# A change to a kernel

A Trainium2 kernel in raw Bass. Each change is traced through the code before it is run; then its result is given, and at the end why.

## The inputs

From the reference program:

~~~python
D_MODEL = 1024
BATCH = 1
SEQ = 256
DEPTH = 4
DEC_BATCH = 1
DEC_SEQ = 1024
PAST_LEN = 512
GRID_W = 64
N_MIXERS = 3
N_A = (DEPTH + 2) // 3
N_B = (DEPTH + 1) // 3
N_C = DEPTH // 3
BRANCH = D_MODEL
HEAD_DIM = 64
N_HEADS = BRANCH // HEAD_DIM
KV_HEADS = 4
GROUPS = N_HEADS // KV_HEADS
MLA_Q_LORA = 384
MLA_KV_LORA = 256
MLA_NOPE = 64
MLA_ROPE = 32
MLA_V = HEAD_DIM
WINDOW = 128
Q_BLOCK = 128
ROPE_THETA = 10000.0
EPS = 1e-6
NEG_INF = -1e30
MLA_IN = MLA_Q_LORA + MLA_KV_LORA + MLA_ROPE + BRANCH
GQA_IN = N_HEADS * HEAD_DIM + 2 * KV_HEADS * HEAD_DIM + BRANCH
kernel_name = "hybrid_diffusion_prefix_mla_gqa_swa_step"
F32 = jnp.float32
_drawn_inputs = setup_inputs
def setup_inputs(seed: int = 0) -> dict:
    key = jax.random.key(seed)
    ks = jax.random.split(key, 26)
    nrm = jax.random.normal
    D = D_MODEL
    return {
        "x_prompt": nrm(ks[0], (BATCH, SEQ, D), F32),
        "x_sample": nrm(ks[1], (DEC_BATCH, DEC_SEQ, D), F32),
        "cache_mla_ckv": nrm(ks[2], (DEC_BATCH, N_A, PAST_LEN, MLA_KV_LORA), F32),
        "cache_mla_kpe": nrm(ks[3], (DEC_BATCH, N_A, PAST_LEN, MLA_ROPE), F32),
        "cache_gqa_k": nrm(ks[4], (DEC_BATCH, N_B, PAST_LEN, KV_HEADS, HEAD_DIM), F32),
        "cache_gqa_v": nrm(ks[5], (DEC_BATCH, N_B, PAST_LEN, KV_HEADS, HEAD_DIM), F32),
        "cache_swa_k": nrm(ks[6], (DEC_BATCH, N_C, PAST_LEN, KV_HEADS, HEAD_DIM), F32),
        "cache_swa_v": nrm(ks[7], (DEC_BATCH, N_C, PAST_LEN, KV_HEADS, HEAD_DIM), F32),
        "c": nrm(ks[8], (DEC_BATCH, D), F32),
        "c_ctx": nrm(ks[9], (D,), F32),
        "norm_g": 1.0 + 0.1 * nrm(ks[10], (DEPTH, D), F32),
        "w_ada": 0.5 * D ** -0.5 * nrm(ks[11], (DEPTH, D, 3 * D), F32),
        "b_ada": 0.01 * nrm(ks[12], (DEPTH, 3 * D), F32),
        "w_out": BRANCH ** -0.5 * nrm(ks[13], (DEPTH, BRANCH, D), F32),
        "mla_w_in": D ** -0.5 * nrm(ks[14], (N_A, D, MLA_IN), F32),
        "mla_q_norm": 1.0 + 0.1 * nrm(ks[15], (N_A, MLA_Q_LORA), F32),
        "mla_w_uq": MLA_Q_LORA ** -0.5 * nrm(ks[16], (N_A, MLA_Q_LORA, N_HEADS * (MLA_NOPE + MLA_ROPE)), F32),
        "mla_kv_norm": 1.0 + 0.1 * nrm(ks[17], (N_A, MLA_KV_LORA), F32),
        "mla_w_ukv": MLA_KV_LORA ** -0.5 * nrm(ks[18], (N_A, MLA_KV_LORA, N_HEADS * (MLA_NOPE + MLA_V)), F32),
        "gqa_w_in": D ** -0.5 * nrm(ks[19], (N_B, D, GQA_IN), F32),
        "gqa_q_norm": 1.0 + 0.1 * nrm(ks[20], (N_B, HEAD_DIM), F32),
        "gqa_k_norm": 1.0 + 0.1 * nrm(ks[21], (N_B, HEAD_DIM), F32),
        "swa_w_in": D ** -0.5 * nrm(ks[22], (N_C, D, GQA_IN), F32),
        "swa_sink": nrm(ks[23], (N_C, N_HEADS), F32),
        "final_norm_g": 1.0 + 0.1 * nrm(ks[24], (D,), F32),
    }
def setup_inputs(seed=0):
    import zlib
    import numpy as np
    out = dict(_drawn_inputs(seed))
    spreads = {}
    factors = {'cache_mla_ckv': 8.0,
     'cache_mla_kpe': 8.0,
     'cache_gqa_k': 8.0,
     'cache_gqa_v': 8.0,
     'cache_swa_k': 6.772,
     'cache_swa_v': 5.69,
     'b_ada': 4.088,
     'mla_q_norm': 8.0,
     'gqa_q_norm': 8.0,
     'swa_sink': 8.0}
    for name, (base, spread) in spreads.items():
        noise = np.random.default_rng([zlib.crc32(name.encode()), seed]).standard_normal(out[name].shape)
        drawn = base * np.exp(spread * noise) if base else spread * noise
        out[name] = __import__('jax').numpy.asarray(drawn.astype(out[name].dtype))
    for name, factor in factors.items():
        out[name] = (out[name] * factor).astype(out[name].dtype)
    return out
~~~

## The kernel

This version passes the check below. Parts that the changes do not touch are left out, as marked.

~~~python
from contextlib import ExitStack
import numpy as np
import concourse.bass as bass
from concourse import mybir
ALU = mybir.AluOpType
ACT = mybir.ActivationFunctionType
AX = mybir.AxisListType
F32 = mybir.dt.float32
F16 = mybir.dt.float16
P = 128
BANK = 512
D = 1024
KD = D // P
LAT, CTX, PAST = 1024, 256, 512
TOK = LAT + CTX
KEYS = PAST + TOK
NKT = KEYS // P
HEADS, KVH, HD = 16, 4, 64
QLORA, KVLORA, ROPE = 384, 256, 32
MLA_QK = HD + ROPE
# ... lines 21 to 24 left out
MAX_UNIT = 16.0
# ... lines 26 to 33 left out
        self.base = 0
    def done(self, n):
        self.base += n
def above_zero(value):
    return not isinstance(value, int) or value > 0
def peeled(eng, n, body):
    body(0, True, n == 1)
    if n > 3:
        with eng.Fori(1, n - 1) as i:
            body(i, False, False)
    else:
        for i in range(1, n - 1):
            body(i, False, False)
    if n > 1:
        body(n - 1, False, True)
def at(i, n=1):
    return slice(i, i + n) if isinstance(i, int) else bass.ds(i, n)
class Program:
    def __init__(self, nc, I, O):
        self.nc, self.I, self.O = nc, I, O
# ... lines 54 to 56 left out
        sb = lambda name, shape, dt: self.top.enter_context(nc.sbuf_tensor(name, shape, dt))
# ... lines 58 to 65 left out
        self.par = sb("params", [P, DEPTH * KD + KD + DEPTH * 24 + 2 * 3 + 2 * 2 + 4 + 16], F32)
        self.sc = sb("silu_c", [P, KD, 2], F32)
        self.ada = sb("ada", [P, 2, 24, 2], F32)
# ... lines 69 to 88 left out
        sb = lambda name, shape, dt: stack.enter_context(self.nc.sbuf_tensor(f"{name}_{n}", shape, dt))
# ... lines 90 to 127 left out
    def start(self, nxt, CK, cache):
        nc, I, S = self.nc, self.I, self.sem
        stack, sb, bank = self.phase()
# ... lines 131 to 134 left out
        s_row, s_ev = S("ada_row"), S("ada_row_taken")
# ... lines 136 to 144 left out
        own = sb("ada_w", [P, 2, 3, KD, P], F32)
# ... lines 146 to 165 left out
        NC = len(TOK_CHUNKS)
        parts = [(c, k) for c in range(NC) for k in range(KD)]
# ... lines 168 to 172 left out
        with nc.Block() as block:
# ... lines 174 to 195 left out
            def _(act):
# ... lines 197 to 218 left out
                for n in range(NC * KD):
                    k, cols, made, gain, shift = place(n)
# ... lines 221 to 282 left out
            def _(dve):
# ... lines 284 to 304 left out
                def product(n):
                    k, cols, made, gain, shift = place(n)
# ... lines 307 to 309 left out
                def low(n):
                    k, cols, made, gain, shift = place(n)
# ... lines 312 to 381 left out
    def out_norm(self, layer, nxt=(), kind=None, CK=None, cache=None):
        nc, I, S = self.nc, self.I, self.sem
        final = kind is None
        stack, sb, bank = self.phase()
# ... lines 386 to 398 left out
        s_whi, s_wlo, s_z, s_ev = S("w_hi"), S("w_lo"), S("z_ready"), S("z_taken")
# ... lines 400 to 405 left out
        NC = len(TOK_CHUNKS)
        done, bank_of, last_in = (0, KD), [], {}
# ... lines 408 to 690 left out
    def project(self, T, KT, weights, rhs, chunks, ring_n, groups, slots, nxt, v_weights=None, begun=False):
        nc = self.nc
        N = chunks[-1][0] + chunks[-1][1]
        stack, sb, bank = self.phase()
        S = self.sem
# ... lines 696 to 726 left out
        s_whi, s_wlo, s_z, s_ev = S("w_hi"), S("w_lo"), S("z_ready"), S("z_taken")
# ... lines 728 to 745 left out
        turn = 0
        for g in groups:
            g["last"] = g["tiles"][-1]
            for t in g["tiles"]:
                owner[t] = g
            if "gate" in g:
                slot = g["last"] % ring_n
# ... lines 753 to 759 left out
            turn = g["s3"] = max(turn, g["s2b"] + (1 if nrm or rope else 0))
# ... lines 761 to 766 left out
                cum["add"] += len(g["tiles"]) - 1
# ... lines 768 to 1007 left out
        s_zn.done(sum(1 for g in posts if g.get("norm") and g.get("rope")))
# ... lines 1009 to 1016 left out
    def values(self, KT, W, lhs, first_kt, cache, new_v, kind, Q, K, pro=None):
        nc = self.nc
        stack, sb, bank = self.phase()
        S = self.sem
# ... lines 1021 to 1042 left out
        with nc.Block() as block:
# ... lines 1044 to 1064 left out
            def _(act):
# ... lines 1066 to 1072 left out
                for n in range(made):
                    kt = first_kt + n
# ... lines 1075 to 1088 left out
            def _(dve):
# ... lines 1090 to 1096 left out
                for n in range(made):
                    kt = first_kt + n
# ... lines 1099 to 1135 left out
    def middle(self, layer_n, CQ, CK, Q, K, pro):
        nc, I = self.nc, self.I
        stack, sb, bank = self.phase()
        S = self.sem
        ROPES, NOPES, KEYT = 4, 8, 8
        SLOTS, DEPTH_W, LANDING, BATCH = 5, 4, 4, 5
        uq, uk, uv = I["mla_uq"][layer_n], I["mla_uk"][layer_n], I["mla_uv"][layer_n]
        QK_, KK_ = QLORA // P, KVLORA // P
# ... lines 1144 to 1160 left out
        units = [(t, kind, j, c0, n) for t, (kind, j) in enumerate(tiles) for c0, n in columns_of[kind]]
# ... lines 1162 to 1173 left out
        for w, t in enumerate(weighted):
            kind, j = tiles[t]
            src = {"rope": uq[j % 12], "nope": uq[(4 + j) % 12], "key": uk[j]}[kind]
            nk = KK_ if kind == "key" else QK_
            after = done_with[weighted[w - DEPTH_W]] if w >= DEPTH_W else 0
            turn = weighted[w - DEPTH_W] + 1 if w >= DEPTH_W else -1
# ... lines 1180 to 1215 left out
        s_whi, s_wlo, s_z, s_ev = S("w_hi"), S("w_lo"), S("z_ready"), S("z_taken")
# ... lines 1217 to 1248 left out
        with nc.Block() as block:
            @block.sync
            def _(sp):
                def load(n):
                    if above_zero(n - LANDING + 1):
                        sp.wait_ge(s_wlo.h, s_wlo.base + n - LANDING + 1)
                    _, _, src, _, nk, _, _ = pieces[n]
# ... lines 1256 to 1292 left out
            def _(act):
                pro["act_first"](act)
                def split_hi(n):
                    _, _, _, dst, nk, after, _ = pieces[n]
# ... lines 1297 to 1301 left out
                for t in range(-1, NT):
# ... lines 1303 to 1309 left out
                    for u in of_tile[t]:
# ... lines 1311 to 1324 left out
                        elif kind == "value":
                            act.activation(staged[batch_of(j) % 2][:, :, 0, j % BATCH], src.rearrange("p (h d) -> p h d", d=HD),
                                           ACT.Copy, scale=1.0 / W_SCALE).then_inc(s_hi.h, 1)
# ... lines 1328 to 1341 left out
            def _(dve):
                pro["dve_first"](dve)
                def split_lo(n):
                    _, _, _, dst, nk, after, _ = pieces[n]
# ... lines 1346 to 1350 left out
                for t in range(-1, NT):
# ... lines 1352 to 1356 left out
                    for u in of_tile[t]:
# ... lines 1358 to 1362 left out
                        if kind == "value":
                            out = staged[batch_of(j) % 2][:, :, :, j % BATCH]
                            dve.scalar_tensor_tensor(out[:, :, 1], src.rearrange("p (h d) -> p h d", d=HD), 1.0 / W_SCALE,
                                                     out[:, :, 0], ALU.mult, ALU.subtract).then_inc(s_lo.h, 1)
# ... lines 1367 to 1379 left out
                    if t in turns_cos:
# ... lines 1381 to 1383 left out
                        dve.wait_ge(s_ev.h, s_ev.base + evicted[done_with[2 * g + 1]])
                        dve.tensor_tensor(ob[:, 0], z[:, 2 * g], self.cos[:], ALU.mult)
                        dve.tensor_tensor(ob[:, 1], z[:, 2 * g + 1], self.cos[:], ALU.mult).then_inc(s_d.h, 1)
                    if t in turns_sin:
# ... lines 1388 to 1391 left out
                        dve.tensor_tensor(y, z[:, 2 * g], self.sin[:], ALU.mult).then_inc(s_d.h, 1)
                    if t in turns_sum:
# ... lines 1394 to 1396 left out
                        dve.tensor_tensor(ob[:, 1], ob[:, 1], y, ALU.add).then_inc(s_st2.h, 1)
# ... lines 1398 to 1400 left out
            def _(pool):
                self.wait_gates(pool)
                pool.memset(K[MLA_QK:MLA_QK + 1, :, 1, :], MAX_UNIT).then_inc(s_row.h, 1)
# ... lines 1404 to 1407 left out
            def _(pe):
                for u, (t, kind, j, c0, n) in enumerate(units):
# ... lines 1410 to 1415 left out
                    if u >= 3:
                        if units[u - 3][1] == "rope":
                            pe.wait_ge(s_ev.h, s_ev.base + evicted[u - 2])
                        else:
                            pe.wait_ge(s_lo.h, s_lo.base + split[u - 2])
                    for h0 in range(0, n, BANK):
                        hn = min(BANK, n - h0)
                        cols = slice(c0 + h0, c0 + h0 + hn)
# ... lines 1424 to 1448 left out
    def wait_gates(self, eng):
        for sem, stored in self.gates_out:
            eng.wait_ge(sem.h, stored)
# ... lines 1452 to 1459 left out
        for dst, src in moves:
# ... lines 1461 to 1464 left out
        for dst, src in ((Q[:, h % 3, 0], q), (Q[0:HD, h % 3, 1], q[0:HD])):
# ... lines 1466 to 1469 left out
        for dst, src in ((K[0:HD, kv % 2, 0], k[0:HD]), (K[HD:P, kv % 2, 0], k[0:HD]), (K[0:HD, kv % 2, 1], k[HD:P])):
            sp.dma_start(dst, src).then_inc(s_lk.h, 16)
    def attention(self, kind, Q, K, ada_layer, nxt, make_values, v_home=None, o_home=None):
        nc = self.nc
        S = self.sem
        stack, sb, bank = self.phase()
        mla, swa = kind == 0, kind == 2
        scale = (MLA_QK if mla else HD) ** -0.5
        mrow = MLA_QK if mla else HD
        wide = 3 * P + KD * 32
        VC = 2 * HD + 1
        if v_home is None:
            V = sb("v_lo_hi_one", [P, 2, NKT, VC + 1], F16)
# ... lines 1483 to 1489 stand in the diff
            rows = self.cos[:, 0:3 * P]
            sc32 = self.cos[:, 3 * P:3 * P + KD * 32].rearrange("p (k m) -> p k m", k=KD)
            A = self.ada[:, ada_layer % 2]
            ada_bias = self.par[:, self.off_b + 24 * ada_layer:self.off_b + 24 * (ada_layer + 1)]
        if swa:
            sink = self.par[:, self.par.shape[1] - 16:]
            es32 = sb("exp_sink", [P, 3, 3, 4], F32)
            sink_raw = sb("sink_raw", [P, HEADS], F32)
# ... lines 1498 to 1501 left out
        units = [(0, 512), (512, 512), (LAT, CTX)]
# ... lines 1503 to 1525 left out
        NS = len(steps)
        last_of = {u: max(j for j, s in enumerate(steps) if s[0] == u) for u in range(3)}
        def maxima_of(u):
            q0, nq = units[u]
            found = []
            for t in range(nq // P):
                if u == 2:
                    found.append(("max", u, t, 0, PAST + LAT, CTX, []))
                elif not swa:
                    found += [("max", u, t, c, c * 512, 512, []) for c in range(3)]
                else:
                    i = q0 // P + t
                    lo, hi = max(i - 1, 0), min(i + 1, LAT // P - 1)
                    masks = ([(0, 1)] if lo == i - 1 else []) + ([((hi - lo) * P, 0)] if hi == i + 1 else [])
                    found += [("max", u, t, 0, 0, PAST, []), ("max", u, t, 1, PAST + lo * P, (hi - lo + 1) * P, masks)]
            return found
        first_of = {u: min(j for j, s in enumerate(steps) if s[0] == u) for u in range(3)}
# ... lines 1543 to 1560 stand in the diff
                made = [(0, e) for e in own[j]] + [(1, e) for e in ahead[j]]
                if j in out_step[b]:
                    made.append((0, ("out", out_step[b][j])))
# ... lines 1564 to 1570 stand in the diff
        ring = [(b, n) for b in range(2) for n in range(len(stream[b]))]
        ring += [None] * (-len(ring) % R)
        place = {bn: n for n, bn in enumerate(ring) if bn}
        before_all = [e for step in ahead for e in step]
# ... lines 1575 to 1577 left out
        def items(b, j, last):
            if last and b == 1:
                return [n for n in at_step[b][j] if stream[b][n][0] == 0 and stream[b][n][1][0] != "out"]
            return at_step[b][j]
        def entry_bank(i, b, n):
            if isinstance(i, int) and i < 0:
                return MB[sum(d for d, e in stream[b][:n]) % 2]
# ... lines 1585 to 1593 stand in the diff
                return so_far(p + P2, on_pool) - so_far(P2 - 1, on_pool)
            return sum(((q % NS) in pooled) == on_pool for q in range(p + 1))
        def wait_lo(eng, i, p):
            on_pool = (p % P2) % NS in pooled
            s = s_pp if on_pool else s_pl
            eng.wait_ge(s.h, s.base + i * so_far(P2 - 1, on_pool) + so_far(p, on_pool))
# ... lines 1600 to 1603 left out
        s_row, s_sc, s_p32, s_ph, s_pl, s_av = (S("ones_beside_v"), S("scores"), S("p_f32"), S("p_hi"), S("p_lo"), S("pv"))
        s_me, s_red, s_m4, s_neg, s_mr = S("max_entry"), S("max_part"), S("max_row"), S("neg_max"), S("m_in_q")
        s_ev, s_den, s_rd, s_on = S("o_taken"), S("den_sink"), S("rden"), S("o_normed")
        s_tr, s_og, s_oh, s_ol = S("o_turned"), S("o_gated"), S("o_hi"), S("o_lo")
        s_es, s_raw = S("exp_sink"), S("sink_raw")
# ... lines 1609 to 1617 left out
        def wait_head(pe, pair, b):
            h = pair * 2 + b
            if mla:
                pe.wait_ge(s_ld[b].h, s_ld[b].base + pair * 64 + 96)
            else:
# ... lines 1623 to 1633 stand in the diff
            sp.dma_start(V[:, b, :, 0:HD], src[:, 1]).then_inc(s_lv[b].h, 16)
        def load_ada(sp, group, b):
            if ada:
                src = self.I["w_ada"][at(group + ada_layer * KD), :, :, b * (KD // 2):(b + 1) * (KD // 2)]
                sp.dma_start(aw[:, b], src.rearrange("a p r k m -> (a p) r k m")).then_inc(s_la[b].h, 16)
        def load_gate(sp, tile):
            sp.dma_start(G[:], self.GS[at(tile)].rearrange("a p n -> (a p) n")).then_inc(s_lg.h, 16)
# ... lines 1641 to 1653 left out
        def take_ada(dve, mb, group):
            out = A[:, at(group * 3, 3), :]
            dve.tensor_tensor(out, mb[:, 0:6].rearrange("p (r c) -> p r c", r=3),
                              ada_bias[:, at(group * 3, 3)].unsqueeze(2).to_broadcast([P, 3, 2]), ALU.add
                              ).then_inc(s_at.h, 1)
# ... lines 1659 to 1666 stand in the diff
                m -= R
# ... lines 1668 to 1674 stand in the diff
                    return
        def wait_taken(pe, i, b, n):
            e = stream[b][n][1]
            if e[0] == "out":
                u = e[1]
                pair = i if u == 0 else i - 1
                if not above_zero(pair + 1):
                    return False
                pe.wait_ge(s_og.h, s_og.base + pair * 3 + u + 1)
# ... lines 1684 to 1690 stand in the diff
            elif hb == 1:
                pe.wait_ge(s_ar.h, s_ar.base + pair + 1)
            elif above_zero(pair):
                pe.wait_ge(s_at.h, s_at.base + pair)
            else:
                return False
            return True
# ... lines 1698 to 1703 left out
        def gate_out(dve, mb, pair, u):
# ... lines 1705 to 1709 left out
            dve.tensor_tensor(og[:, q0:q0 + nq], mb[:, 0:nq], G[:, q0:q0 + nq], ALU.mult).then_inc(s_og.h, 1)
# ... lines 1711 to 1718 left out
        def emit_entry(pe, i, b, n):
            mb = entry_bank(i, b, n)
# ... lines 1721 to 1728 left out
            hd, k = pair * 2 + hb, order.index(e)
# ... lines 1730 to 1732 left out
            if e[0] == "max":
                _, u, t, c, k0, nk, masks = e
# ... lines 1735 to 1755 left out
            else:
                u = e[1]
                r = mb.bitcast(F16)
                pe.wait_ge(s_neg.h, s_neg.base + hd * 3 + nturn[k] + 1)
# ... lines 1760 to 1763 left out
        def take_entry(dve, i, b, n):
            e = stream[b][n][1]
            if e[0] == "out":
                pair = i if e[1] == 0 else i - 1
                if above_zero(pair + 1):
                    gate_out(dve, entry_bank(i, b, n), pair, e[1])
                return
            pair, hb = head_of(i, b, n)
            hd, k = pair * 2 + hb, order.index(e)
            if e[0] == "ada" and hb == 0 and above_zero(pair):
                dve.wait_ge(s_me.h, s_me.base + hd * NE + k + 1)
                take_ada(dve, entry_bank(i, b, n), pair - 1)
            if e[0] == "ada" and hb == 1:
                if above_zero(pair):
                    dve.wait_ge(s_at.h, s_at.base + pair)
                dve.wait_ge(s_me.h, s_me.base + hd * NE + k + 1)
                dve.tensor_copy(rows, entry_bank(i, b, n)[:, 0:3 * P]).then_inc(s_ar.h, 1)
            if e[0] != "max":
                return
            _, u, t, c, k0, nk, masks = e
            o = turn_order[u]
            par = (3 * hb + o) % 2
            dve.wait_ge(s_me.h, s_me.base + hd * NE + k + 1)
# ... lines 1787 to 1805 stand in the diff
                return
            pair, hb = head_of(i, b, n)
            hd, k = pair * 2 + hb, order.index(e)
            u = e[1]
            q0, nq = units[u]
            o, nt = turn_order[u], nq // P
            r = entry_bank(i, b, n).bitcast(F16)
            act.wait_ge(s_me.h, s_me.base + hd * NE + k + 1)
            act.activation(Q[mrow:mrow + 1, q_slot(hd, hb), 0 if mla else 1, q0:q0 + nq], r[0:1, 0:nq], ACT.Copy
                           ).then_inc(s_mr.h, 1)
            if swa:
                act.wait_ge(s_neg.h, s_neg.base + hd * 3 + o + 1)
                if above_zero(hd - 2):
                    act.wait_ge(s_rd.h, s_rd.base + (hd - 3) * 3 + u + 1)
                act.activation(es32[:, hd % 3, u, 0:nt], negm[:, (3 * hb + o) % 2, 0:nt], ACT.Exp, scale=scale * MAX_UNIT,
                               bias=sink[:, at(hd)]).then_inc(s_es.h, 1)
        def values_first(pool):
            pool.memset(negm[:], 0.0).then_inc(s_nz.h, 1)
            pool.memset(V[:, :, :, 2 * HD:], 1.0).then_inc(s_row.h, 1)
        def maxima_first(dve):
            if swa:
                self.wait_gates(dve)
                dve.tensor_scalar(sink_raw[:], sink, 1.0 / scale, None, ALU.mult).then_inc(s_raw.h, 1)
# ... lines 1829 to 1831 left out
        before = [n for n, (d, e) in enumerate(stream[1]) if d == 1]
# ... lines 1833 to 1839 left out
        halves = [slice(0, KD // 2), slice(KD // 2, KD)]
        landing = [sb(f"next_w_f32_{n}", [P, KD // 2, P], F32)[:] for n in range(2 if swa else 1)]
        if not swa:
# ... lines 1843 to 1849 stand in the diff
        rd = sb("recip_den", [P, 2, 4], F32)
        if o_home is None:
            o_n = sb("o_normed", [P, TOK // P, P], F32)
# ... lines 1853 to 1858 left out
        with nc.Block() as block:
            @block.sync
            def _(sp):
# ... lines 1862 to 1864 left out
                def body(i, first, last):
                    for j in range(2):
                        if last and j == 1:
                            continue
                        h = i * 2 + j
                        kv = (i + j) // 2
                        if above_zero(h * NS):
                            sp.wait_ge(s_sc.h, s_sc.base + h * NS)
                        if mla:
                            if not (first and j == 0):
                                self.load_qk(sp, Q, K, h + 1, 1 - j)
                        else:
                            if h + 2 < HEADS:
                                self.load_q(sp, Q, h + 2)
                            if h % 4 == 1 and h + 3 < HEADS:
                                self.load_k(sp, K, h // 4 + 1)
                        if above_zero(h * NS):
                            sp.wait_ge(s_av.h, s_av.base + h * NS)
                        load_v(sp, h + 1, kv, 1 - j)
                        load_ada(sp, i + j, 1 - j)
                        if j == 0 and not first:
                            sp.wait_ge(s_og.h, s_og.base + i * 3)
                            load_gate(sp, i)
                pairs_of_heads(sp, body)
                for b in range(3):
                    if not mla:
                        sp.wait_ge(s_lq[b].h, s_lq[b].base + 32 * len(range(b, HEADS, 3)))
                for b in range(2):
                    if mla:
                        sp.wait_ge(s_ld[b].h, s_ld[b].base + 64 * NB + 32)
                    else:
                        sp.wait_ge(s_lk[b].h, s_lk[b].base + 48 * (KVH // 2))
                    sp.wait_ge(s_lv[b].h, s_lv[b].base + 32 * NB)
                    if ada:
                        sp.wait_ge(s_la[b].h, s_la[b].base + 16 * NB)
                sp.wait_ge(s_lg.h, s_lg.base + 16 * NB)
            @block.tensor
            def _(pe):
                def pv(i, p):
                    q = p % P2
                    b = q // NS
                    u, blocks, cols = steps[q % NS]
                    g = i * P2 + p
                    un = 3 * b + u - (6 if p < 0 else 0)
                    wait_lo(pe, i, p)
                    first = q % NS == first_of[u]
                    if not above_zero(g):
                        pe.wait_ge(s_row.h, s_row.base + 1)
                    if first and u == 0:
                        pe.wait_ge(s_lv[b].h, s_lv[b].base + i * 32 + 32)
                    if first and above_zero(i * 6 + un):
                        pe.wait_ge(s_ev.h, s_ev.base + i * 6 + un)
                    fresh = first
                    for kt, q0, nq, off, _ in blocks:
                        for j in range(nq // P):
# ... lines 1920 to 1935 stand in the diff
                            g = i * P2 + p
                            todo = items(b, p % NS, last)
                            if p % NS == first_of[u]:
                                pe.wait_ge(s_mr.h, s_mr.base + (i * 2 + b) * 3 + turn_order[u] + 1)
                            if above_zero(g - 1):
                                pe.wait_ge(s_ph.h, s_ph.base + g - 1)
                            for n, (kt, q0, nq, off, masks) in enumerate(blocks):
                                dst = SB[p % 2][:, off // BANK, off % BANK:off % BANK + nq]
                                ops = pairs(i * 2 + b, b, slice(kt * P, (kt + 1) * P), slice(q0, q0 + nq))
                                for m, (lhs, rhs) in enumerate(ops):
                                    scored = pe.matmul(dst, lhs, rhs, start=(m == 0),
                                                       stop=(m == len(ops) - 1),
                                                       skip_group_check=swa)
                                for m, (mo, which) in enumerate(masks):
                                    scored = pe.matmul(SB[p % 2][:, mo // BANK, mo % BANK:mo % BANK + P], negi,
                                                       mask_below if which else mask_above, start=False,
                                                       stop=True, skip_group_check=True)
                                if n == 0:
                                    for k in todo[:1]:
                                        emit_entry(pe, i, b, k)
# ... lines 1956 to 1968 stand in the diff
                                turn_out(pe, MB[0], NB - 1, 0)
                pairs_of_heads(pe, body)
                if ada:
# ... lines 1972 to 1974 left out
                pe.wait_ge(s_ph.h, s_ph.base + HEADS * NS)
                for u in range(2):
                    q0, nq = units[u]
                    if u == 1:
                        pe.wait_ge(s_og.h, s_og.base + 3 * NB - 2)
# ... lines 1980 to 1986 left out
                            pe.matmul(bank[0][:, u], self.w0[:, 0, a, k], self.H[:, h, k, q0:q0 + nq],
                                      start=(k == 0 and m == 0), stop=(k == KD - 1 and m == 2))
            @block.scalar
# ... lines 1990 to 2031 stand in the diff
                    u = steps[q % NS][0]
                    if q % NS != last_of[u]:
                        return
                    un = 3 * (q // NS) + u - (6 if e < 0 else 0)
                    b = q // NS
                    nt = units[u][1] // P
# ... lines 2038 to 2065 stand in the diff
                        if last and NS <= p < P2 and out_step[1].get(p % NS) == 0:
                            gate_out(dve, MB[0], NB - 1, 0)
                    if first:
                        self.next_lo(dve, nx)
                pairs_of_heads(dve, body)
                if ada:
                    dve.wait_ge(s_me.h, s_me.base + HEADS * NE + 1)
                    take_ada(dve, MB[1], KD - 1)
                    dve.wait_ge(s_at.h, s_at.base + KD)
                    dve.scalar_tensor_tensor(A[:, KD:2 * KD, :], A[:, KD:2 * KD, :], 1.0,
                                             self.norm_g(ada_layer).unsqueeze(2).to_broadcast([P, KD, 2]),
                                             ALU.add, ALU.mult).then_inc(s_fin.h, 1)
# ... lines 2078 to 2080 left out
            def _(pool):
# ... lines 2082 to 2086 left out
                def norm(i, un):
                    b, u = (un // 3) % 2, un % 3
                    q0, nq = units[u]
                    nt, n = nq // P, i * 6 + un
                    pool.wait_ge(s_ev.h, s_ev.base + n + 1)
                    pool.wait_ge(s_rd.h, s_rd.base + n + 1)
                    if b == 0 and above_zero(i):
                        pool.wait_ge(s_tr.h, s_tr.base + i * 3 + u - 2)
# ... lines 2095 to 2124 stand in the diff
        for b in range(2):
            if mla:
                s_ld[b].done(64 * NB + 32)
# ... lines 2128 to 2131 left out
        for b in range(3):
            if not mla:
                s_lq[b].done(32 * len(range(b, HEADS, 3)))
        G_ = HEADS * NS
        for s in (s_sc, s_p32, s_ph, s_av):
            s.done(G_)
# ... lines 2138 to 2144 stand in the diff
            s.done(3 * NB)
        s_ol.done(3 * NB + 3)
        if swa:
            for s in (s_es, s_den):
                s.done(3 * HEADS)
# ... lines 2150 to 2156 left out
def build(nc, I, O):
# ... lines 2158 to 2161 left out
    for layer, kind in enumerate(KINDS):
        n = seen[kind]
        seen[kind] += 1
        own = ExitStack()
        def head_slots():
            return (own.enter_context(nc.sbuf_tensor(f"q_slots_{layer}", [P, 2 if kind == 0 else 3, 2, TOK], F16)),
                    own.enter_context(nc.sbuf_tensor(f"k_slots_{layer}", [P, 2, 2, KEYS], F16)))
# ... lines 2169 to 2261 left out
def kernel(**inputs):
# ... lines 2263 to 2266 left out
    ins = {}
# ... lines 2268 to 2297 left out
    for name in ("gqa", "swa"):
        w = a[f"{name}_w_in"][0]
        q, k, v, gate = np.split(w, [D, D + KVH * HD, D + 2 * KVH * HD], axis=1)
        cols = []
# ... lines 2302 to 2318 left out
    I = {k: nc.dram_tensor("in_" + k, v.shape, F32, kind="ExternalInput").ap() for k, v in ins.items()}
# ... lines 2320 to 2333 left out
~~~

## The check

Each version is built for the chip and then run in the instruction-level simulator with its race detector on. The run must end, and the outputs must be finite and agree with the reference within bounds. A version can fail by a data race, a semaphore race, a deadlock, NaN or inf, wrong values, a read of memory that it has not written, or a refusal by the build. The simulator fills memory that was never written with NaN and refuses most reads of bytes that still belong to an earlier tile.

## Change 1, to the kernel above

~~~diff
--- before.py
+++ after.py
@@ -1483,7 +1483,6 @@
         else:
             V = v_home[:].rearrange("p s k n -> p (s k n)")[:, 0:2 * NKT * (VC + 1)].rearrange("p (b t c) -> p b t c", b=2, c=VC + 1)
         mx = sb("max_parts", [P, 3, 4, 3], F32)
-        m4 = sb("max_rows", [P, 3, 4], F32)
         negm = sb("neg_max", [P, 2, P + 4], F16)
         ada = ada_layer is not None
         if ada:
@@ -1543,18 +1542,18 @@
         a_, b_, c_ = maxima_of(0), maxima_of(1), maxima_of(2)
         turn = lambda u: ("turn", u)
         parts = {0: 2 if swa else 3, 1: 2 if swa else 3, 2: 1}
-        out_step = [{3: 1, 4: 2}, {8: 0}] if swa else [{5: 1, 6: 2}, {10: 0}]
+        out_step = [{4: 1, 5: 2}, {8: 0}] if swa else [{5: 1, 6: 2}, {11: 0}]
         mod = [("ada",)] if ada else []
         if swa:
-            own = [b_[4:6], b_[6:8] + c_[:1], c_[1:] + [turn(1)], [turn(2)], [], [], [], [], []]
-            ahead = [[], [], a_[:1], a_[1:2], a_[2:4], a_[4:7], a_[7:] + b_[:1], [turn(0)] + b_[1:3], mod + b_[3:4]]
+            own = [b_[4:6], b_[6:8] + c_[:1], c_[1:], [turn(1)], [turn(2)], [], [], [], []]
+            ahead = [[], [], a_[:1], a_[1:2], a_[2:3], a_[3:5], a_[5:], b_[:3], [turn(0)] + b_[3:4] + mod]
         else:
-            own = [b_[5:7], b_[7:9] + c_[:1], c_[1:] + b_[9:11], b_[11:] + [turn(2)], [turn(1)]] + [[]] * 8
-            ahead = [[]] * 4 + [a_[:2], a_[2:4], a_[4:6], a_[6:8], a_[8:10], a_[10:] + b_[:1], mod + b_[1:2],
-                                [turn(0)] + b_[2:3], b_[3:5]]
+            own = [b_[5:7], b_[7:9] + c_[:1], c_[1:] + b_[9:11], b_[11:], [turn(2)], [turn(1)]] + [[]] * 7
+            ahead = [[]] * 4 + [a_[:2], a_[2:3], a_[3:5], a_[5:7], a_[7:9], a_[9:11], a_[11:] + b_[:2], mod + b_[2:3],
+                                [turn(0)] + b_[3:5]]
         order = [e for step in ahead for e in step] + [e for step in own for e in step]
         NE = len(order)
-        NM = NE - 3 - ada
+        NM = NE - 6 - ada
         stream, at_step = [[], []], [[], []]
         for b in range(2):
             for j in range(NS):
@@ -1564,7 +1563,8 @@
                 at_step[b].append(list(range(len(stream[b]), len(stream[b]) + len(made))))
                 stream[b] += made
         count = lambda k, which: sum(e[0] in which for e in order[:k])
-        nmax = [count(k, ("max",)) for k in range(NE + 1)]
+        last_max = [e for u in range(3) for e in maxima_of(u)[-1:]]
+        nmax = [sum(e[0] == "max" and e not in last_max for e in order[:k]) for k in range(NE + 1)]
         nturn = [count(k, ("turn",)) for k in range(NE + 1)]
         turns = [e[1] for e in order if e[0] == "turn"]
         turn_order = {u: n for n, u in enumerate(turns)}
@@ -1585,9 +1585,9 @@
             return MB[place[b, n] % R]
         P2 = 2 * NS
         NB = HEADS // 2
-        fours = next(n for n in range(P2) if (P2 - 4 * n) % 3 == 0)
-        slot = [p % 3 for p in range(P2 - 4 * fours)] + [p % 4 for p in range(4 * fours)]
-        back = [next(d for d in range(1, P2) if slot[p - d] == slot[p]) for p in range(P2)]
+        LAG = 3
+        def slot(i, p):
+            return (i * P2 + p) % 4
         pooled = [0, 2, 4, 6] if swa else [1, 3, 5, 7, 9, 11]
         def so_far(p, on_pool):
             if p < 0:
@@ -1623,11 +1623,8 @@
                 pe.wait_ge(s_lq[h % 3].h, s_lq[h % 3].base + 32 * (h // 3 + 1))
                 pe.wait_ge(s_lk[h // 4 % 2].h, s_lk[h // 4 % 2].base + 48 * (h // 8 + 1))
         def pairs_of_heads(eng, body):
-            if mla:
-                peeled(eng, NB, body)
-            else:
-                for i in range(NB):
-                    body(i, i == 0, i == NB - 1)
+            for i in range(NB):
+                body(i, i == 0, i == NB - 1)
         def load_v(sp, h, kv, b):
             src = self.VS[at(h if mla else kv)].rearrange("a p s t c -> (a p) s t c")
             sp.dma_start(V[:, b, :, HD:2 * HD], src[:, 0]).then_inc(s_lv[b].h, 16)
@@ -1659,8 +1656,9 @@
         def wait_bank(pe, i, b, n):
             if isinstance(i, int) and i < 0:
                 earlier = [m for m in range(n) if stream[b][m][0] == 1]
-                if len(earlier) >= 2:
-                    wait_taken(pe, i, b, earlier[-2])
+                for m in earlier[-2::-2]:
+                    if wait_taken(pe, i, b, m):
+                        return
                 return
             m = place[b, n]
             while True:
@@ -1668,7 +1666,8 @@
                 if m < 0:
                     m, i = m + len(ring), i - 1
                 if isinstance(i, int) and i < 0:
-                    pe.wait_ge(s_red.h, s_red.base + sum(e[0] == "max" for e in before_all))
+                    pe.wait_ge(s_red.h, s_red.base + nmax[len(before_all)])
+                    pe.wait_ge(s_neg.h, s_neg.base + 1)
                     pe.wait_ge(s_mr.h, s_mr.base + sum(e[0] == "turn" for e in before_all))
                     return
                 if ring[m] is not None and wait_taken(pe, i, *ring[m]):
@@ -1684,7 +1683,9 @@
                 return True
             pair, hb = head_of(i, b, n)
             hd, k = pair * 2 + hb, order.index(e)
-            if e[0] == "max":
+            if e in last_max:
+                pe.wait_ge(s_neg.h, s_neg.base + hd * 3 + turn_order[e[1]] + 1)
+            elif e[0] == "max":
                 pe.wait_ge(s_red.h, s_red.base + hd * NM + nmax[k + 1])
             elif e[0] == "turn":
                 pe.wait_ge(s_mr.h, s_mr.base + hd * 3 + nturn[k + 1])
@@ -1787,19 +1788,24 @@
             nt = units[u][1] // P
             if not above_zero(hd):
                 dve.wait_ge(s_nz.h, s_nz.base + 1)
-            dve.tensor_reduce(mx[:, o, t, c:c + 1], entry_bank(i, b, n)[:, 0:nk], AX.X, ALU.max).then_inc(s_red.h, 1)
-            if t == nt - 1 and c == parts[u] - 1:
-                dve.wait_ge(s_red.h, s_red.base + hd * NM + nmax[k + 1])
-                dve.tensor_reduce(m4[:, o, 0:nt], mx[:, o, 0:nt, 0:parts[u]], AX.X, ALU.max).then_inc(s_m4.h, 1)
-                dve.wait_ge(s_m4.h, s_m4.base + hd * 3 + o + 1)
-                if swa:
-                    if above_zero(hd * 3 + o - 1):
-                        dve.wait_ge(s_es.h, s_es.base + hd * 3 + o - 1)
-                    dve.tensor_scalar(negm[:, par, 0:nt], m4[:, o, 0:nt], sink_raw[:, at(hd)], -1.0 / MAX_UNIT,
-                                      ALU.max, ALU.mult).then_inc(s_neg.h, 1)
-                else:
-                    dve.tensor_scalar(negm[:, par, 0:nt], m4[:, o, 0:nt], -1.0 / MAX_UNIT, None, ALU.mult
-                                      ).then_inc(s_neg.h, 1)
+            mb = entry_bank(i, b, n)
+            found = dve.tensor_reduce(mx[:, o, t, c:c + 1], mb[:, 0:nk], AX.X, ALU.max)
+            if e not in last_max:
+                found.then_inc(s_red.h, 1)
+                return
+            found.then_inc(s_m4.h, 1)
+            dve.wait_ge(s_red.h, s_red.base + hd * NM + nmax[k])
+            dve.wait_ge(s_m4.h, s_m4.base + hd * 6 + 2 * o + 1)
+            dve.tensor_reduce(mb[:, 0:nt], mx[:, o, 0:nt, 0:parts[u]], AX.X, ALU.max).then_inc(s_m4.h, 1)
+            dve.wait_ge(s_m4.h, s_m4.base + hd * 6 + 2 * o + 2)
+            if swa:
+                if above_zero(hd * 3 + o - 1):
+                    dve.wait_ge(s_es.h, s_es.base + hd * 3 + o - 1)
+                dve.tensor_scalar(negm[:, par, 0:nt], mb[:, 0:nt], sink_raw[:, at(hd)], -1.0 / MAX_UNIT,
+                                  ALU.max, ALU.mult).then_inc(s_neg.h, 1)
+            else:
+                dve.tensor_scalar(negm[:, par, 0:nt], mb[:, 0:nt], -1.0 / MAX_UNIT, None, ALU.mult
+                                  ).then_inc(s_neg.h, 1)
         def copy_rows(act, i, b, n):
             e = stream[b][n][1]
             if e[0] != "turn":
@@ -1843,7 +1849,7 @@
             landing.append(self.cos[:, wide:wide + KD // 2 * P].rearrange("p (k m) -> p k m", m=P))
         nx += [(landing[n], nxt[1][:, k], self.w0[:, 1, :, k]) for n, k in enumerate(halves)]
         G = sb("gate_rows", [P, TOK], F32)
-        p32 = sb("p_f32", [P, 2, 1024], F32)
+        p32 = sb("p_f32", [P, 3, 1024], F32)
         ph = sb("p_hi", [P, 4, 1024], F16)
         pl = sb("p_lo", [P, 4, 1024], F16)
         o_raw = sb("o_den", [P, 2, 4, HD + 1], F32)
@@ -1920,16 +1926,16 @@
                             t = (q0 - units[u][0]) // P + j
                             o = OB[:, t * (HD + 1):(t + 1) * (HD + 1)]
                             sel = slice(off + j * P, off + j * P + P)
-                            pe.matmul(o, ph[:, slot[q], sel], V[:, b, kt, HD:VC], start=fresh, stop=False,
+                            pe.matmul(o, ph[:, slot(i, p), sel], V[:, b, kt, HD:VC], start=fresh, stop=False,
                                       skip_group_check=True)
                             fresh = False
-                            pe.matmul(o[:, 0:HD], ph[:, slot[q], sel], V[:, b, kt, 0:HD], start=False, stop=False,
+                            pe.matmul(o[:, 0:HD], ph[:, slot(i, p), sel], V[:, b, kt, 0:HD], start=False, stop=False,
                                       skip_group_check=True)
-                            ins = pe.matmul(o, pl[:, slot[q], sel], V[:, b, kt, HD:VC], start=False, stop=True,
+                            ins = pe.matmul(o, pl[:, slot(i, p), sel], V[:, b, kt, HD:VC], start=False, stop=True,
                                             skip_group_check=True)
                     ins.then_inc(s_av.h, 1)
                 def body(i, first, last):
-                    for p in range(P2 + 2):
+                    for p in range(P2 + LAG):
                         if p < P2:
                             b = p // NS
                             u, blocks, cols = steps[p % NS]
@@ -1956,13 +1962,14 @@
                             scored.then_inc(s_sc.h, 1)
                             for k in todo[1:2]:
                                 emit_entry(pe, i, b, k)
-                        if (p >= 2 or not first) and (p < P2 or last):
-                            pv(i, p - 2)
+                        if (p >= LAG or not first) and (p < P2 or last):
+                            pv(i, p - LAG)
                         if p < P2:
                             for k in todo[2:]:
                                 emit_entry(pe, i, b, k)
                             if last and b == 1 and p % NS in out_step[1] and out_step[1][p % NS] == 0:
                                 pe.wait_ge(s_red.h, s_red.base + HEADS * NM)
+                                pe.wait_ge(s_neg.h, s_neg.base + 3 * HEADS)
                                 pe.wait_ge(s_mr.h, s_mr.base + 3 * HEADS)
                                 if ada:
                                     pe.wait_ge(s_ar.h, s_ar.base + KD)
@@ -1990,42 +1997,42 @@
             def _(act):
                 act.preload_act_table_set(ORDER_SET)
                 def take_o(i, p):
-                    q = (p - 2) % P2
+                    q = (p - LAG) % P2
                     u = steps[q % NS][0]
                     if q % NS == last_of[u]:
-                        un = 3 * (q // NS) + u - (6 if p < 2 else 0)
+                        un = 3 * (q // NS) + u - (6 if p < LAG else 0)
                         nt = units[u][1] // P
-                        act.wait_ge(s_av.h, s_av.base + i * P2 + p - 1)
+                        act.wait_ge(s_av.h, s_av.base + i * P2 + p - LAG + 1)
                         if above_zero(i * 6 + un - 1):
                             act.wait_ge(s_on.h, s_on.base + i * 6 + un - 1)
                         act.activation(o_raw[:, un % 2, 0:nt].rearrange("p t c -> p (t c)"), OB[:, 0:nt * (HD + 1)],
                                        ACT.Copy).then_inc(s_ev.h, 1)
                 def body(i, first, last):
-                    for p in range(P2 + (2 if last else 0)):
+                    for p in range(P2 + (LAG if last else 0)):
                         if p < P2:
                             b = p // NS
                             cols = steps[p % NS][2]
                             g = i * P2 + p
                             src = SB[p % 2][:].rearrange("p b n -> p (b n)")[:, 0:cols]
+                            for k in items(b, p % NS, last):
+                                copy_rows(act, i, b, k)
                             act.wait_ge(s_sc.h, s_sc.base + g + 1)
-                            if above_zero(g - 1):
-                                wait_lo(act, i, p - 2)
-                            act.activation(p32[:, p % 2, 0:cols], src, ACT.Exp, scale=scale).then_inc(s_p32.h, 1)
-                        if p >= 2 or not first:
+                            if above_zero(g - 2):
+                                wait_lo(act, i, p - 3)
+                            act.activation(p32[:, g % 3, 0:cols], src, ACT.Exp, scale=scale).then_inc(s_p32.h, 1)
+                        if p >= LAG or not first:
                             take_o(i, p)
                         if p < P2:
-                            if above_zero(g - back[p] + 1):
-                                act.wait_ge(s_av.h, s_av.base + g - back[p] + 1)
-                            act.activation(ph[:, slot[p], 0:cols], src, ACT.Exp, scale=scale).then_inc(s_ph.h, 1)
-                            for k in items(b, p % NS, last):
-                                copy_rows(act, i, b, k)
+                            if above_zero(g - 3):
+                                act.wait_ge(s_av.h, s_av.base + g - 3)
+                            act.activation(ph[:, slot(i, p), 0:cols], src, ACT.Exp, scale=scale).then_inc(s_ph.h, 1)
                     if first:
                         self.next_hi(act, nx)
                 pairs_of_heads(act, body)
             @block.vector
             def _(dve):
                 def inverse(i, p, first):
-                    e = p - 3
+                    e = p - LAG - 1
                     if e < 0 and first:
                         return
                     q = e % P2
@@ -2038,28 +2045,25 @@
                     dve.wait_ge(s_ev.h, s_ev.base + i * 6 + un + 1)
                     den = o_raw[:, un % 2, 0:nt, HD]
                     if swa:
-                        hd = i * 2 + b - (2 if e < 0 else 0)
-                        dve.wait_ge(s_es.h, s_es.base + hd * 3 + turn_order[u] + 1)
-                        dve.tensor_tensor(rd[:, un % 2, 0:nt], den, es32[:, hd % 3, u, 0:nt], ALU.add
-                                          ).then_inc(s_den.h, 1)
                         dve.wait_ge(s_den.h, s_den.base + i * 6 + un + 1)
-                        den = rd[:, un % 2, 0:nt]
                     dve.reciprocal(rd[:, un % 2, 0:nt], den).then_inc(s_rd.h, 1)
                 def body(i, first, last):
-                    for p in range(P2 + (3 if last else 0)):
+                    for p in range(P2 + (LAG + 1 if last else 0)):
                         b = p // NS
                         found = items(b, p % NS, last) if p < P2 else []
-                        for k in found[:2]:
+                        for k in found[:1]:
                             take_entry(dve, i, b, k)
                         if p <= P2 and not (first and p == 0) and (p - 1) % P2 % NS not in pooled:
                             q = (p - 1) % P2
                             cols = steps[q % NS][2]
                             g = i * P2 + p - 1
                             dve.wait_ge(s_ph.h, s_ph.base + g + 1)
-                            if above_zero(g - back[q] + 1):
-                                dve.wait_ge(s_av.h, s_av.base + g - back[q] + 1)
-                            dve.tensor_tensor(pl[:, slot[q], 0:cols], p32[:, q % 2, 0:cols], ph[:, slot[q], 0:cols],
+                            if above_zero(g - 3):
+                                dve.wait_ge(s_av.h, s_av.base + g - 3)
+                            dve.tensor_tensor(pl[:, g % 4, 0:cols], p32[:, g % 3, 0:cols], ph[:, g % 4, 0:cols],
                                               ALU.subtract).then_inc(s_pl.h, 1)
+                        for k in found[1:2]:
+                            take_entry(dve, i, b, k)
                         inverse(i, p, first)
                         for k in found[2:]:
                             take_entry(dve, i, b, k)
@@ -2095,30 +2099,44 @@
                     pool.tensor_tensor(o_n[:, q0 // P:q0 // P + nt, HD * b:HD * b + HD], o_raw[:, un % 2, 0:nt, 0:HD],
                                        rd[:, un % 2, 0:nt].unsqueeze(2).to_broadcast([P, nt, HD]), ALU.mult
                                        ).then_inc(s_on.h, 1)
+                def add_sink(i, un):
+                    if not swa:
+                        return
+                    b, u = (un // 3) % 2, un % 3
+                    hd, nt = i * 2 + un // 3, units[u][1] // P
+                    den = o_raw[:, un % 2, 0:nt, HD]
+                    pool.wait_ge(s_ev.h, s_ev.base + i * 6 + un + 1)
+                    pool.wait_ge(s_es.h, s_es.base + hd * 3 + turn_order[u] + 1)
+                    pool.tensor_tensor(den, den, es32[:, hd % 3, u, 0:nt], ALU.add).then_inc(s_den.h, 1)
                 def p_lo(i, p):
                     g = i * P2 + p
                     cols = steps[p % NS][2]
                     pool.wait_ge(s_ph.h, s_ph.base + g + 1)
-                    if above_zero(g - back[p] + 1):
-                        pool.wait_ge(s_av.h, s_av.base + g - back[p] + 1)
-                    pool.tensor_tensor(pl[:, slot[p], 0:cols], p32[:, p % 2, 0:cols], ph[:, slot[p], 0:cols],
+                    if above_zero(g - 3):
+                        pool.wait_ge(s_av.h, s_av.base + g - 3)
+                    pool.tensor_tensor(pl[:, g % 4, 0:cols], p32[:, g % 3, 0:cols], ph[:, g % 4, 0:cols],
                                        ALU.subtract).then_inc(s_pp.h, 1)
                 def body(i, first, last):
                     for b in range(2):
                         for j in range(NS):
+                            for u in range(3):
+                                done = last_of[u] + LAG
+                                un = 3 * b + u - 3 * (done // NS)
+                                if done % NS == j and (i or un >= 0):
+                                    add_sink(i, un)
+                                un = 3 * b + u - 3 * ((done + 1) // NS)
+                                if (done + 1) % NS == j and (i or un >= 0):
+                                    norm(i, un)
                             if j in pooled:
                                 p_lo(i, b * NS + j)
-                            if j in (1, 2) and not (first and b == 0):
-                                norm(i, 3 * b - 3 + j)
-                            if j == last_of[0] + 3:
-                                norm(i, 3 * b)
                             if b == 0 and not first and j in out_step[0]:
                                 split_out(pool, i - 1, out_step[0][j])
                         if b == 1:
                             split_out(pool, i, 0)
                     if last:
-                        norm(i, 4)
-                        norm(i, 5)
+                        for un in (4, 5):
+                            add_sink(i, un)
+                            norm(i, un)
                         split_out(pool, i, 1)
                         split_out(pool, i, 2)
                 pairs_of_heads(pool, body)
@@ -2138,7 +2156,7 @@
         s_pl.done(NB * so_far(P2 - 1, False))
         s_pp.done(NB * so_far(P2 - 1, True))
         s_row.done(1); s_nz.done(1); s_me.done(HEADS * NE); s_red.done(HEADS * NM)
-        s_m4.done(3 * HEADS)
+        s_m4.done(6 * HEADS)
         for s in (s_neg, s_mr, s_ev, s_rd, s_on):
             s.done(3 * HEADS)
         for s in (s_tr, s_og, s_oh):
~~~

### Trace

1. Hunks, in order.
- `m4` is dropped (48 bytes per partition).
- `out_step`, `own`, `ahead` are rescheduled, and `NM` becomes `NE - 6 - ada`.
- `nmax` counts only maxima outside the new `last_max`.
- `slot`/`back` become `LAG = 3` and `(i * P2 + p) % 4`.
- `pairs_of_heads` is always unrolled.
- `wait_bank` and `wait_taken` free a last maximum's bank by `s_neg`.
- `take_entry` puts row maxima in the PSUM bank `mb`; `s_m4` counts 6 per head.
- `p32` gets 3 slots (+4096 bytes).
- PE `pv` lags by 3. ACT `take_o` and `copy_rows` move. DVE `inverse` and `pl` move.
- GpSimd gains `add_sink`, and `norm` has a new schedule.
- `s_m4.done(6 * HEADS)`.

2. Schedule lists. Non-SWA `own` has 6+7=13 entries and `ahead` 4+9=13, so NS=13 as before. `a_` has 12 entries, cut 2,1,2,2,2,2,1. `b_` is cut 2,1,2 ahead, then 2,2,2,1 own; `c_` is 1,1. SWA has 9 and 9: `a_` 1,1,1,2,3 makes 8, and `b_` 3,1 then 2,2 makes 8. Every entry appears once.

3. Do the counts agree? Maxima number NE-3-ada, and three of them increment `s_m4` instead of `s_red`, giving NE-6-ada. DVE meets the last maxima as a, c, b in the non-SWA case (steps 10, 2, 3), while the turns come 0, 2, 1. In SWA they are a, b, c (steps 6, 1, 2) and turns 0, 1, 2. So `hd * 6 + 2 * o + 1` and `+ 2` match o=0,1,2 in issue order: head 0 waits 1,2,3,4,5,6, head 1 starts at 7, and head 15 ends at 96 = 6·16. This closes.

4. Row maxima in PSUM. The first reduction reads `mb[:, 0:nk]` and increments `s_m4`. DVE waits for it and for `s_red.base + hd * NM + nmax[k]`, then writes `mb[:, 0:nt]` from `mx`, waits again, and reads `mb` into `negm`. The write is fp32, a 4-byte dtype as the Trainium skill's PSUM page requires of VectorE, and each instruction has at most one PSUM tensor input. Can PE overwrite the bank early? `if e in last_max: pe.wait_ge(s_neg.h, ...)` holds it until the final read. `mx` is read only by the second reduction, whose completion DVE has waited for.

5. Bank reuse at the start. With i<0, two banks alternate, and `earlier[-2::-2]` walks back on the same bank past an unread ada entry. On entering i=0, the fallback waits `nmax[len(before_all)]`, `s_neg` 1 and `s_mr` 1. `before_all` holds exactly one last maximum and one turn. At the other end, PE waits `s_neg` 3·16 before reusing `MB[0]`. Both are covered.

6. `negm` has two slots. Is one rewritten before the turn two back has read it? Non-SWA turns run at steps 12, 4, 5. The write at step 10 needs the step-4 turn, step 2 needs the previous head's step-5 turn, and step 3 needs the step-12 turn. Each write follows a wait on `s_me` for a later PE entry, which covers that turn. SWA also reads `negm` in ACT's exp, and `s_es >= hd * 3 + o - 1` orders that. For o=2 this is the step-8 exp of the step before the head, so no cycle arises.

7. P slots. ACT writes `p32[g % 3]` after `wait_lo(act, i, p - 3)` once g≥3: g=3 reuses slot 0 and waits for lo 0. At g=26 (i=1, p=0), p-3=-3 maps to position 23 and lo 23 through `so_far`. `ph` slot g%4 waits `s_av >= g - 3`, meaning pv g-4 is done: g=4 waits 1, g=207 waits 204. DVE and GpSimd use the same g%4 and g%3, and PE's `slot(i, p)` at i=1, p=-3 is 23%4=3, equal to g%4. P2 is 26 or 18, both even, so `SB[p % 2]` still alternates.

8. PE tail. `range(P2 + LAG)` with last runs pv through P2-1; other pairs carry the last three over as p=-3..-1. `un` subtracts 6 there. The first pv of a unit waits `s_ev >= i*6+un`, so the single `OB` is drained. V for head h-1 is overwritten only after `s_av >= h*NS`.

9. `take_o`. At p, `s_av >= i*P2 + p - 2` means pv(p-3) is done. Units with last steps 5, 11, 12 are taken at 8, then 1 and 2 of the next head. p<3 subtracts 6, and the tail p=26..28 gives q=23..25. The `s_on` wait protects the two `o_raw` slots.

10. Does `copy_rows` before the exp make a cycle? ACT at step p waits for the turn PE emits at step p. Each turn is item 0 (steps 12, 4, 5; SWA 8, 3, 4), emitted after the first block of scores, which needs `s_ph` for p-2 and, at a unit's first step, `s_mr`. Its `s_neg` comes from a maximum at least one full step earlier. The bank's earlier entry is taken by DVE or ACT within step p-1 or earlier, which needs at most ph(p-2). PE's first-of-unit waits are met: step 6 needs turn 1 copied at 5, step 12 needs turn 2 copied at 4, SWA step 4 needs turn 1 at 3, and SWA step 8 needs turn 2 at 4. No cycle.

11. `take_o` inside ACT step p waits for pv(p-3), which PE issues after items 0 and 1 of step p. Their banks are freed by DVE's step p-1 items, including `found[2:]`; these follow `inverse` for p-5, whose `s_ev` ACT gave at p-2. This closes.

12. `add_sink`. SWA last steps are 3, 7, 8, so sinks run at 6, 1, 2 and norms at 7, 2, 3. For i=0, b=0, negative `un` is skipped; at b=1, `un` 1..3 appear, and 4 and 5 come in the tail. `hd = i*2 + un//3` gives -1 correctly. DVE waits `s_den >= i*6+un+1` before the reciprocal of `den`. GpSimd touches only SBUF. Can ACT overwrite `es32` or `o_raw` while they are read? `s_rd` follows `s_den`, and `s_on` follows `s_rd`, so both reuse waits carry the order. The neighbouring `norm` reads columns 0:HD, disjoint from column HD, so the warning about unsynchronised Q7 cores does not apply; partitions also map one to one.

13. GpSimd ordering. At SWA j=2: norm of unit 1 needs DVE step 2, whose sink ran at j=1; then sink 2, then `p_lo`. ACT needs lo(2) only at step 5. Out entries at 4, 5, 8 (non-SWA 5, 6, 11) follow the norms at 2, 3, 7 (2, 3, 9). `split_out` comes after, so nothing loops back.

14. Space. `p32` grows 4096 bytes and `m4` frees 48. The total cannot be formed because other allocations are left out. Remaining uses of `back`, `slot` or `m4` in omitted lines cannot be checked either.

15. Weighing. No fault was found. The riskiest new access is the row maximum in a bank that PE reuses, closed by `pe.wait_ge(s_neg.h, ...)` in `wait_taken`. The remaining doubt is SBUF space and a subtle wait cycle. The forecast is a pass.

Verdict before the run: it passes the check (chance of passing: 82 in 100).

### Result

The version failed with a data race.

~~~text
PsumBankConflict: PSUM bank conflict (core 0): PE WRITE(bank2) and the earlier Activation READ(bank2) both use PSUM bank 4, partitions 0-31, and nothing orders them: the earlier instruction is Activation instruction #230 and engine PE is only synchronized with Activation instructions through #227.
Prior Instruction I-11531 : ACT Activation wait:S[s_max_entry]>=30 out=[dt.float16@q_slots_0_set+492032:[[5120, 1], [1, 512]]] in=[dt.float16@bank2_set:[[2048, 1], [1, 512]], 0, 1, 0] func=ActivationFunctionType.Copy  update:S[s_m_in_q]++1
Current Instruction I-3657 :  PE Matmult wait:S[s_neg_max]>=3 out=[dt.float16@bank2_set:[[2048, 128], [1, 128]]] in=[dt.float16@const_f16_set:[[640, 128], [1, 128]], dt.float16@neg_max_3_set:[[264, 128], [1, 128]]] start_tensor_calc=True stop_tensor_calc=True is_transpose=True tile_size=(128, 128) tile_position=(0, 0) 
~~~

## Trying a fix

PE's turn(1) matmul of head 0 waits for s_neg_max>=3, but the ACT copy of that same entry, waiting only for s_max_entry>=30, has already read bank2. `hd * NE + k + 1` assumes that a head's `own` entries all precede the next head's `ahead` ones. With NE=30, turn(2) is entry 29, then `ahead[4]` emits `a_[:2]` as 30 and 31, and turn(1), now in step 5, is 32. Moving `copy_rows` before the `s_sc` wait removed its other cover. SWA has the same slip: `ahead[2]` and `ahead[3]` precede turns in steps 3 and 4, and some maxima over-wait. Waits need actual emission positions, without ahead entries in the last head. Computing these keeps the schedule and mends every printed `s_me` entry wait; restoring the `s_sc` order would leave over-waits.

~~~diff
--- before.py
+++ after.py
@@ -1573,4 +1573,8 @@
         place = {bn: n for n, bn in enumerate(ring) if bn}
         before_all = [e for step in ahead for e in step]
+        emitted = [(0, k) for k in range(len(before_all))]
+        emitted += [(h + d, order.index(e)) for h in range(HEADS) for d, e in stream[h % 2]
+                    if e[0] != "out" and h + d < HEADS]
+        entered = {entry: n + 1 for n, entry in enumerate(emitted)}
         def head_of(i, b, n):
             b += stream[b][n][0]
@@ -1773,10 +1777,10 @@
             hd, k = pair * 2 + hb, order.index(e)
             if e[0] == "ada" and hb == 0 and above_zero(pair):
-                dve.wait_ge(s_me.h, s_me.base + hd * NE + k + 1)
+                dve.wait_ge(s_me.h, s_me.base + entered[hd, k])
                 take_ada(dve, entry_bank(i, b, n), pair - 1)
             if e[0] == "ada" and hb == 1:
                 if above_zero(pair):
                     dve.wait_ge(s_at.h, s_at.base + pair)
-                dve.wait_ge(s_me.h, s_me.base + hd * NE + k + 1)
+                dve.wait_ge(s_me.h, s_me.base + entered[hd, k])
                 dve.tensor_copy(rows, entry_bank(i, b, n)[:, 0:3 * P]).then_inc(s_ar.h, 1)
             if e[0] != "max":
@@ -1785,5 +1789,5 @@
             o = turn_order[u]
             par = (3 * hb + o) % 2
-            dve.wait_ge(s_me.h, s_me.base + hd * NE + k + 1)
+            dve.wait_ge(s_me.h, s_me.base + entered[hd, k])
             nt = units[u][1] // P
             if not above_zero(hd):
@@ -1817,5 +1821,5 @@
             o, nt = turn_order[u], nq // P
             r = entry_bank(i, b, n).bitcast(F16)
-            act.wait_ge(s_me.h, s_me.base + hd * NE + k + 1)
+            act.wait_ge(s_me.h, s_me.base + entered[hd, k])
             act.activation(Q[mrow:mrow + 1, q_slot(hd, hb), 0 if mla else 1, q0:q0 + nq], r[0:1, 0:nq], ACT.Copy
                            ).then_inc(s_mr.h, 1)
~~~

Each reader now waits for exactly the emission that fills its bank: 32 instead of 30 for the reported copy. The total stays `HEADS * NE`, because the last head omits entries for a seventeenth head. `s_red`, `s_neg` and `s_mr` keep their own order. No memory is added. The risks are a left-out increment or wait that assumes another order, and a later SWA cycle or race which the first failure hid. These leave moderate doubt; a pass is likely. Chance of passing: 77 in 100.

The patched version deadlocked.

~~~text
DeadlockException: Deadlock detected!
simulate(): machine quiescent with 6 timeline(s) still parked — deadlock:
  Core 0: ACT waits for PE, PE waits for DVE, DVE waits for ACT.
  Core 0: ACT is stuck at I-39624 (Activation, kernel.py:1824): s_max_entry (Sem169) is 1313 and must be >= 1314. PE I-38289 (Matmult, kernel.py:1766) would add 1, but comes 2 instructions after I-38287, where PE is stuck; 465 more instructions would add to it.
  Core 0: PE is stuck at I-38287 (EventSemaphore, just before kernel.py:1766): s_max_part (Sem170) is 976 and must be >= 977. DVE I-44635 (TensorReduce, kernel.py:1796) would add 1, but comes 307 instructions after I-40981, where DVE is stuck; 367 more instructions would add to it.
[cut]
~~~

### A second try, on top of the first

The first fault is gone: layers 0 and 1 pass, and a fault that it hid now shows in the SWA layer. PE waits for s_max_part 977. The two earlier layers leave 2*16*23 = 736, and 977-736 = 241 = 16*15+1: the first ahead maximum of head 16, which `items` drops in the last head. PE must still emit head 15's turn(2), whose completion ACT awaits as 1314. The change put turn(2) in step 4; the stream reads b, b, b, b, c, c, A0, turn(1), A1, turn(2), so three places back, likely the ring's `R`, is A0. `wait_bank` never skips entries that are not emitted. `wait_taken` must return False for them, so that the walk reaches the last `b_` maximum, freed by `s_neg`. This single place covers every such ring entry.

~~~diff
--- before.py
+++ after.py
@@ -1688,4 +1688,6 @@
             pair, hb = head_of(i, b, n)
             hd, k = pair * 2 + hb, order.index(e)
+            if hd >= HEADS:
+                return False
             if e in last_max:
                 pe.wait_ge(s_neg.h, s_neg.base + hd * 3 + turn_order[e[1]] + 1)
~~~

Only entries of the absent head 16 are skipped, so every real reader of a bank is still waited for. Turn(2) of head 15 then waits for the preceding `b_` maximum through `s_neg`, which DVE reaches before. The final gate output still waits for all of `s_red`, `s_neg` and `s_mr`. No count or space changes. The SWA layer's left-out tail lines, the last MLA layer and the numerical comparison have not been reached, but the earlier MLA layer ran; a pass is likely. Chance of passing: 84 in 100.

The patched version passed the check.

The run confirms both patches together in the simulator, though the patched version was not run on a chip. They cure both faults and give up neither the schedule nor the early copy. "`wait_taken` must return False" is too strong: a schedule without a dropped entry three places before turn(2) would also do. "`wait_bank` never skips entries that are not emitted" is too broad: `wait_taken` already returned False for `out` entries before the first pair, and only the dropped `ahead` entries were not skipped. The ring distance was a guess at left-out lines, marked likely. The three `entered` waits on DVE were not tested alone.

## Why change 1 failed

A wait on one cumulative semaphore names an entry only if its number is the count that PE's real emission sequence reaches with that entry. `order` gives that count only where all of a head's `own` precede the next head's `ahead`. Before the change, the MLA and GQA schedule kept that order. The SWA schedule did not, and the `s_sc` wait ahead of `copy_rows` likely protected its turn.

The second rule is that a bank may be waited for only through an entry that is emitted. `items` drops the `ahead` entries in the last head, but `ring` keeps them. Before the change, turn(2) stood in step 3, and the entry three places before it was the head's own last `c_` maximum.

A chip is harmed by the first fault: ACT could copy bytes from before the transpose into Q. The Trainium skill's PSUM page also says that a TensorE write meeting a ScalarE read in one bank and quadrant raises an error.

The trace in hindsight. Step 10 went wrong. It took "ACT at step p waits for the turn PE emits at step p" as a fact and never evaluated the wait on `s_me`, so it looked only for cycles. Step 2 checked that "Every entry appears once", but not that the emission sequence matches `order`. Step 3 compared DVE's counts with its own sequence and left PE's `s_me` count out.

The SWA branch had the same fault, which the first run did not reach: at step 2 the next head's first maximum brings the count to NE - 1, which is what turn(1) of step 3 waits for.

Step 5 checked bank reuse at the start and at `MB[0]`, and wrote "Both are covered". It did not follow `wait_bank` through the last head, where `items` leaves out entries that the ring still holds. Step 10's "No cycle" is false for turn(2) of the last SWA head, and so is step 11's "Their banks are freed by DVE's step p-1 items": the entry waited for there is never emitted. Step 15 carried both faults into the forecast.

The kernel before the change already overlapped two heads in its SWA branch, with turn(2) at step 3 and `a_[:1]` at step 2. There `copy_rows` followed `act.wait_ge(s_sc.h, s_sc.base + g + 1)`. The change moved the copy before that wait, and step 10 weighed the move only for a cycle, not for the order that the wait had supplied.

To carry over. When a schedule of entries is rearranged and consumers wait on one cumulative semaphore computed from an index in `order`, list the producer's real emission sequence across the overlap of two heads and compare each count. Repeat this for the last head, and check that no bank wait names an entry which is left out there. When a copy moves ahead of another wait, check whether that wait was supplying the order.
